# A change to a kernel

A Trainium2 kernel in Tile for eight cores. Each change is traced through the code before it is run; then its result is given, and at the end why.

## The inputs

From the reference program:

~~~python
D_MODEL = 1024
BATCH = 1
SEQ = 256
DEPTH = 2
N_MIXERS = 2
M_EXPAND = 2
M_D_INNER = M_EXPAND * D_MODEL
M_HEAD_DIM = 64
M_HEADS = M_D_INNER // M_HEAD_DIM
M_GROUPS = 8
M_HPG = M_HEADS // M_GROUPS
M_STATE = 128
M_CONV = 4
M_CHUNK = 128
M_CONV_DIM = M_D_INNER + 2 * M_GROUPS * M_STATE
M_IN_DIM = M_D_INNER + M_CONV_DIM + M_HEADS
M_NORM_GROUP = M_D_INNER // M_GROUPS
A_HEADS = D_MODEL // 128
A_HEAD_DIM = D_MODEL // A_HEADS // 2
A_V_DIM = 2 * A_HEAD_DIM
A_QK_DIM = A_HEADS * 2 * A_HEAD_DIM
A_QBLOCK = 128
FFN_DIM = ((8 * D_MODEL // 3 + 255) // 256) * 256
N_EXPERTS = 8
TOP_K = 2
EXPERT_DIM = 7 * D_MODEL // 2
MOE_BLOCK = 256
EPS = 1e-6
kernel_name = "hybrid_ssd_diffattn_moe_adaln"
~~~

## The kernel

This version passes the check below.

~~~python
import math
import concourse.bass as bass
from concourse import mybir
ALL = ("core_a", "core_b", "hbm")
BF = mybir.dt.bfloat16
F32 = mybir.dt.float32
I32 = mybir.dt.int32
ACT = mybir.ActivationFunctionType
ALU = mybir.AluOpType
AX = mybir.AxisListType
GROUPS = [list(range(8))]
EPS = 1e-6
LAMBDA_INIT = 0.8 - 0.6 * math.exp(-0.3)
NEG = -1e30
LNEXP = "natural_log_exp_and_others"
def input_shard_spec():
    return {
        "c": (None, ALL),
        "ada_w0": (ALL, None),
        "ada_w1": (ALL, None),
        "m_dt_bias": (ALL,),
        "m_a_log": (ALL,),
        "m_d_skip": (ALL,),
        "m_norm_g": (ALL,),
        "m_w_out": (ALL, None),
        "ffn_w_gate": (None, ALL),
        "ffn_w_up": (None, ALL),
        "ffn_w_down": (ALL, None),
        "a_w_o": (ALL, None),
        "moe_w_gate": (None, None, ALL),
        "moe_w_up": (None, None, ALL),
        "moe_w_down": (None, ALL, None),
    }
def kernel(tc, ins, outs):
    nc = tc.nc
    V, S, T, GP = nc.vector, nc.scalar, nc.tensor, nc.gpsimd
    out = outs[0]
    ins = {n: v[tuple(slice(None) for _ in v.shape)] for n, v in ins.items()}
    x = ins["x"][0]
    pid = nc.sync.partition_id()
    D = nc.sync.dma_start
    ES = 22528
    cst = tc.alloc_tile_pool(name="cst", bufs=1)
    ac = tc.alloc_tile_pool(name="ac", bufs=1)
    wk = tc.alloc_tile_pool(name="wk", bufs=1)
    moe = tc.alloc_tile_pool(name="moe", bufs=1)
    big = tc.alloc_tile_pool(name="big", bufs=1)
    ps = tc.alloc_tile_pool(name="ps", bufs=8, space=bass.MemoryType.PSUM)
    pools = [cst, ac, wk, moe, big, ps]
    def bump(pool, start):
        pos = [start]
        def alloc(shape, dt, name):
            n = 4 if dt in (F32, I32) else 2
            for d in shape[1:]:
                n *= d
            t = pool.tile(shape, dt, name=name, offset=pos[0])
            pos[0] += (n + 31) // 32 * 32
            return t
        alloc.pos = pos
        return alloc
    walloc = bump(big, 3 * ES)
    e1 = bump(moe, 0)
    e2 = bump(moe, 4160)
    e3 = bump(moe, 0)
    def wt(shape, nm):
        return walloc(shape, BF, nm)
    def bank(dt=F32):
        return ps.tile([128, 512 if dt == F32 else 1024], dt, name="bank", tag="bank")
    def mm(o, l, r, st, sp):
        T.matmul(o, lhsT=l, rhs=r, start=st, stop=sp)
    ET = mybir.EngineType
    reg = tc.manual_schedule(engines={ET.Activation, ET.PE, ET.DVE, ET.Pool, ET.SP})
    reg.__enter__()
    cT = cst.tile([128, 1], BF, name="cT")
    D(out=cT[:], in_=ins["c"].rearrange("o p -> p o"))
    ada0a = wt([128, 2048], "ada0a")
    xt_off = e1.pos[0]
    xt = e1([128, 2, 1024], BF, "xt")
    for i in range(2):
        D(out=xt[:, i, :], in_=x[128 * i:128 * i + 128, :])
    D(out=ada0a[:], in_=ins["ada_w0"][:, 0:2048])
    BR = (0, 64)
    brow = cst.tile([112, 128], BF, name="brow")
    D(out=brow[0:48, :], in_=ins["ada_b0"].rearrange("(a b) -> a b", b=128))
    win = ins["m_w_in"].rearrange("(k p) f -> p k f", p=128)
    w_bc = wt([128, 8, 256], "w_bc")
    w_x = wt([128, 8, 256], "w_x")
    w_z = wt([128, 8, 256], "w_z")
    prow = cst.tile([32, 128], BF, name="prow")
    V.memset(prow[:], 0.0)
    cw, cb = ins["m_conv_w"], ins["m_conv_b"]
    w_dt = cst.tile([128, 8, 4], BF, name="w_dt")
    D(out=w_dt[:], in_=win[:, :, bass.ds(pid * 4 + 6144, 4)])
    D(out=w_bc[:, :, 0:128], in_=win[:, :, bass.ds(pid * 128 + 4096, 128)])
    for b in range(2):
        D(out=prow[8 + 4 * b:12 + 4 * b, :], in_=cw[:, bass.ds(pid * 128 + 2048 + 1024 * b, 128)])
    D(out=prow[18:20, :], in_=cb[2048:4096].rearrange("(b r) -> b r", b=2)[:, bass.ds(pid * 128, 128)])
    D(out=w_bc[:, :, 128:256], in_=win[:, :, bass.ds(pid * 128 + 5120, 128)])
    D(out=prow[0:8, :], in_=cw[:, bass.ds(pid * 256, 256)].rearrange("t (j c) -> t j c", j=2))
    D(out=prow[16:18, :], in_=cb[bass.ds(pid * 256, 256)].rearrange("(j c) -> j c", j=2))
    D(out=w_x[:], in_=win[:, :, bass.ds(pid * 256 + 2048, 256)])
    hp = cst.tile([8, 2], BF, name="hp")
    for j, n in enumerate(("m_dt_bias", "m_a_log")):
        for h in range(2):
            D(out=hp[4 * h:4 * h + 4, j:j + 1], in_=ins[n].unsqueeze(1))
    D(out=w_z[:], in_=win[:, :, bass.ds(pid * 256, 256)])
    ada0b = wt([128, 4096], "ada0b")
    for q in range(2):
        D(out=ada0b[:, 2048 * q:2048 * q + 2048], in_=ins["ada_w0"][:, 2048 * q + 2048:2048 * q + 4096])
    dsk = cst.tile([128, 2], BF, name="dsk")
    w_mo = wt([128, 2, 1024], "w_mo")
    D(out=w_mo[:], in_=ins["m_w_out"].rearrange("(k p) f -> p k f", p=128))
    ada1 = wt([128, 6144], "ada1")
    for q in range(3):
        D(out=ada1[:, 2048 * q:2048 * q + 2048], in_=ins["ada_w1"][:, 2048 * q:2048 * q + 2048])
    for q in range(2):
        D(out=dsk[64 * q:64 * q + 64, :],
          in_=ins["m_d_skip"].rearrange("(j q) -> q j", q=2)[q:q + 1, :].to_broadcast([64, 2]))
    prow2 = cst.tile([32, 128], BF, name="prow2")
    V.memset(prow2[:], 0.0)
    D(out=prow2[0:2, :], in_=ins["m_norm_g"].rearrange("(a b) -> a b", b=128))
    D(out=prow2[2:3, :], in_=ins["a_subln_g"].unsqueeze(0))
    D(out=prow2[4:12, :], in_=ins["final_g"].rearrange("(a b) -> a b", b=128))
    D(out=brow[64:112, :], in_=ins["ada_b1"].rearrange("(a b) -> a b", b=128))
    xo = cst.tile([128, 2, 128], BF, name="xo")
    D(out=xo[:], in_=x.rearrange("(i p) d -> p i d", p=128)[:, :, bass.ds(pid * 128, 128)])
    w_fg = wt([128, 8, 352], "w_fg")
    w_fu = wt([128, 8, 352], "w_fu")
    for w, n in ((w_fg, "ffn_w_gate"), (w_fu, "ffn_w_up")):
        for h in range(4):
            D(out=w[:, 2 * h:2 * h + 2], in_=ins[n].rearrange("(k p) f -> p k f", p=128)[:, 2 * h:2 * h + 2])
    w_fd = wt([128, 3, 1024], "w_fd")
    for t in range(2):
        D(out=w_fd[:, t, :], in_=ins["ffn_w_down"][128 * t:128 * t + 128, :])
    D(out=w_fd[0:96, 2, :], in_=ins["ffn_w_down"][256:352, :])
    walloc.pos[0] = 5 * ES + 14336
    wqkv = ins["a_w_qkv"].rearrange("(k p) f -> p k f", p=128)
    w_qkv = wt([128, 3, 8, 128], "w_qkv")
    w_o = wt([128, 1024], "w_o")
    D(out=w_o[:], in_=ins["a_w_o"])
    wro = cst.tile([128, 8], BF, name="wro")
    D(out=wro[:], in_=ins["moe_w_router"][bass.ds(pid * 128, 128), :])
    lamv = cst.tile([128, 4, 64], BF, name="lamv")
    for j, n in enumerate(["a_lam_q1", "a_lam_k1", "a_lam_q2", "a_lam_k2"]):
        D(out=lamv[:, j, :], in_=ins[n].unsqueeze(0).to_broadcast([128, 64]))
    wes, wds = [], []
    for e in range(8):
        o = (e % 6) * ES
        wes.append(big.tile([128, 8, 896], BF, name=f"we{e}", offset=o))
        wds.append(big.tile([128, 4, 1024], BF, name=f"wd{e}", offset=o + 14336))
    def load_expert(e):
        mg = ins["moe_w_gate"][e].rearrange("(k p) f -> p k f", p=128)
        mu = ins["moe_w_up"][e].rearrange("(k p) f -> p k f", p=128)
        md = ins["moe_w_down"][e]
        n = 1 if e < 5 else 2
        for k in range(0, 8, n):
            D(out=wes[e][:, k:k + n, 0:448], in_=mg[:, k:k + n, :])
            D(out=wes[e][:, k:k + n, 448:896], in_=mu[:, k:k + n, :])
        n = 512 * n
        for t in range(3):
            for c in range(0, 1024, n):
                D(out=wds[e][:, t, c:c + n], in_=md[128 * t:128 * t + 128, c:c + n])
        GP.memset(wds[e][64:128, 3, :], 0.0)
        D(out=wds[e][0:64, 3, :], in_=md[384:448, :])
    ev0 = e1([128, 8, 16], F32, "evm0")
    mods_cc = tc.collective(replica_groups=GROUPS, shared_outs=[ev0[:]], sems=1)
    cc0 = mods_cc.__enter__()
    iob = cst.tile([128, 512], BF, name="iob")
    GP.iota(iob[:], pattern=[[1, 512]], base=-255, channel_multiplier=0, allow_small_or_imprecise_dtypes=True)
    ident = cst.tile([128, 128], BF, name="ident")
    V.memset(ident[:], 0.0)
    GP.affine_select(out=ident[:], in_=ident[:], compare_op=ALU.not_equal, fill=1.0, base=0,
                     pattern=[[-1, 128]], channel_multiplier=1)
    identf = cst.tile([128, 128], F32, name="identf")
    V.tensor_copy(identf[:], ident[:])
    ones = cst.tile([128, 128], BF, name="ones")
    V.memset(ones[:], 1.0)
    onesf = cst.tile([128, 128], F32, name="onesf")
    V.memset(onesf[:], 1.0)
    mneg = cst.tile([128, 128], BF, name="mneg")
    V.memset(mneg[:], 0.0)
    GP.affine_select(out=mneg[:], in_=mneg[:], compare_op=ALU.is_ge, fill=NEG, base=0,
                     pattern=[[1, 128]], channel_multiplier=-1)
    mcau = cst.tile([128, 128], BF, name="mcau")
    V.memset(mcau[:], 0.0)
    GP.affine_select(out=mcau[:], in_=mcau[:], compare_op=ALU.is_ge, fill=NEG, base=0,
                     pattern=[[-1, 128]], channel_multiplier=1)
    epst = cst.tile([128, 1], F32, name="epst")
    V.memset(epst[:], EPS)
    onet = cst.tile([128, 1], F32, name="onet")
    V.memset(onet[:], 1.0)
    sgn = cst.tile([8, 1], F32, name="sgn")
    V.memset(sgn[:], 1.0)
    V.memset(sgn[0:4, :], -1.0)
    A3 = e1([96, 256], BF, "A3")
    V.memset(A3[:], 0.0)
    on8s = e1([8, 256], F32, "on8s")
    V.memset(on8s[:], 1.0)
    selc = cst.tile([96, 8], BF, name="selc")
    GP.tensor_tensor(selc[:], ident[0:96, 0:8], ident[0:96, 32:40], ALU.add)
    GP.tensor_tensor(selc[:], selc[:], ident[0:96, 64:72], ALU.add)
    sel3 = e1([96, 4, 128], BF, "sel3")
    GP.tensor_copy(sel3[:], selc[:, 0:4].unsqueeze(2).to_broadcast([96, 4, 128]))
    nsel3 = e1([96, 4, 256], BF, "nsel3")
    GP.tensor_copy(nsel3[:], selc[:, 4:8].unsqueeze(2).to_broadcast([96, 4, 256]))
    selb = e1([32, 4, 256], BF, "selb")
    V.tensor_scalar(selb[:], ident[0:32, 16:20].unsqueeze(2).to_broadcast([32, 4, 256]), 0.5, None, op0=ALU.mult)
    ltri = cst.tile([128, 128], BF, name="ltri")
    GP.affine_select(out=ltri[:], in_=ones[:], compare_op=ALU.is_gt, fill=0.0, base=0,
                     pattern=[[1, 128]], channel_multiplier=-1)
    def fill(n):
        b = bank()
        for _ in range(n):
            mm(b[:], iob[:, 0:128], iob[:], True, True)
    fill(6)
    vid = nc.vector.partition_id()
    cs = cst.tile([128, 1], F32, name="cs")
    S.activation(cs[:], cT[:], ACT.Silu)
    nc.scalar.preload_act_table_set(LNEXP)
    chl = cst.tile([128, 2], BF, name="chl")
    V.tensor_copy(chl[:, 0:1], cs[:])
    V.tensor_tensor(chl[:, 1:2], cs[:], chl[:, 0:1], ALU.subtract)
    mods = cst.tile([128, 96], F32, name="mods")
    def adaln(wsrc, ncol, part):
        pm = bank()
        for j in range(ncol):
            mm(pm[:, 2 * j:2 * j + 2], wsrc(j), chl[:], True, True)
        V.tensor_reduce(out=part, in_=pm[:, 0:2 * ncol].rearrange("p (j t) -> p j t", t=2), axis=AX.X, op=ALU.add)
    def gather_mods(part, n, nm):
        ev = e1([128, 8, n], F32, nm)
        with tc.collective(replica_groups=GROUPS, shared_outs=[ev[:]], sems=1) as cc:
            (s,) = cc.sems
            inc = cc.remote_dma_broadcast_einops(ev[:], part, remote_sem=s, repeat="R p f -> S p R f")
            cc.wait_inc(s, inc, acquire=[ev[:]])
        return ev
    def sum_mods(ev, bias, dst):
        V.tensor_reduce(out=dst, in_=ev[:].rearrange("p r j -> p j r"), axis=AX.X, op=ALU.add)
        V.tensor_tensor(dst, dst, bias, ALU.add)
    ssx = cst.tile([128, 2, 2], F32, name="ssx")
    xr_off = e1.pos[0]
    xr = e1([128, 2, 1024], BF, "xr")
    h1 = e1([128, 8, 256], BF, "h1")
    for i in range(2):
        S.activation(xr[:, i, 0:512], xt[:, i, 0:512], ACT.Square, scale=1.0 / 32, accum_out=ssx[:, i, 0:1])
        V.scalar_tensor_tensor(xr[:, i, 512:1024], xt[:, i, 512:1024], 1.0 / 1024, xt[:, i, 512:1024],
                               op0=ALU.mult, op1=ALU.mult, accum_out=ssx[:, i, 1:2])
    def rstd(o, ms):
        S.activation(o, ms, ACT.Ln, bias=epst[0:o.shape[0], :])
        S.activation(o, o, ACT.Exp, scale=-0.5)
    rx = cst.tile([128, 2], F32, name="rx")
    V.tensor_tensor(rx[:], ssx[:, :, 0], ssx[:, :, 1], ALU.add)
    rstd(rx[:], rx[:])
    part0 = cst.tile([128, 16], F32, name="part0")
    adaln(lambda j: ada0a[:, 128 * j:128 * j + 128], 16, part0[:])
    inc0 = cc0.remote_dma_broadcast_einops(ev0[:], part0[:], remote_sem=cc0.sems[0], repeat="R p f -> S p R f")
    cc0.wait_inc(cc0.sems[0], inc0, acquire=[ev0[:]])
    mods_cc.__exit__(None, None, None)
    w_dt8 = cst.tile([128, 8, 8], BF, name="w_dt8")
    for h in range(2):
        GP.tensor_copy(w_dt8[:, :, 4 * h:4 * h + 4], w_dt[:])
    pb = bank(BF)
    bcol = cst.tile([128, 96], F32, name="bcol")
    def bias_cols(l):
        T.transpose(pb[:, 48 * l:48 * l + 48], brow[BR[l]:BR[l] + 48, :], ident[BR[l]:BR[l] + 48, BR[l]:BR[l] + 48])
        V.tensor_copy(bcol[:, 48 * l:48 * l + 48], pb[:, 48 * l:48 * l + 48])
        for m in (1, 4):
            sl = bcol[:, 48 * l + 8 * m:48 * l + 8 * m + 8]
            V.tensor_scalar(sl, sl, 1.0, None, op0=ALU.add)
    bias_cols(0)
    fill(2)
    pxs = [bank(BF) for _ in range(2)]
    for i in range(2):
        V.tensor_scalar(xr[:, i, :], xt[:, i, :], rx[:, i:i + 1], None, op0=ALU.mult)
        for k in range(8):
            T.transpose(pxs[k // 4][:, 256 * (k % 4) + 128 * i:256 * (k % 4) + 128 * i + 128],
                        xr[:, i, 128 * k:128 * k + 128], ident[:])
    fill(4)
    px = bank(BF)
    T.transpose(px[:, 0:32], prow[:], ident[0:32, 0:32])
    pcol = cst.tile([128, 32], F32, name="pcol")
    sum_mods(ev0, bcol[:, 0:16], mods[:, 0:16])
    V.tensor_copy(pcol[:], px[:, 0:32])
    for k in (0, 4, 1, 5, 2, 6, 3, 7):
        o = pxs[k // 4][:, 256 * (k % 4):256 * (k % 4) + 256]
        if k < 4:
            V.tensor_scalar(h1[:, k, :], o, mods[:, 8 + k:9 + k], mods[:, k:k + 1], op0=ALU.mult, op1=ALU.add)
        else:
            S.activation(h1[:, k, :], o, ACT.Identity, bias=mods[:, k:k + 1], scale=mods[:, 8 + k:9 + k])
    hpf = cst.tile([8, 2], F32, name="hpf")
    V.tensor_copy(hpf[:], hp[:])
    aneg = cst.tile([8, 1], F32, name="aneg")
    S.activation(aneg[:], hpf[:, 1:2], ACT.Exp)
    V.tensor_tensor(aneg[:], aneg[:], sgn[:], ALU.mult)
    pdt = bank()
    for n, k in enumerate((0, 4, 1, 5, 2, 6, 3, 7)):
        mm(pdt[0:8, 0:256], w_dt8[:, k, :], h1[:, k, :], n == 0, n == 7)
    pcs = e1([128, 4, 256], BF, "pcs")
    lhs = {0: lambda k: w_x[:, k, 0:128], 1: lambda k: w_x[:, k, 128:256],
           2: lambda k: w_bc[:, k, 0:128], 3: lambda k: w_bc[:, k, 128:256]}
    au = e1([8, 256], F32, "au")
    u = e1([8, 256], F32, "u")
    V.tensor_scalar(u[:], pdt[0:8, 0:256], hpf[:, 0:1], None, op0=ALU.add)
    V.scalar_tensor_tensor(au[:], u[:], -1.0, u[:], op0=ALU.mult, op1=ALU.min)
    dgc = e1([128, 4, 4, 128], BF, "dgc")
    for j in (2, 3, 0, 1):
        for t in range(4):
            c = 2 * t + j if j < 2 else 4 * j + t
            (GP if t < 2 else V).tensor_scalar(dgc[:, j, t, :], ident[:], pcol[:, c:c + 1], 0.5, op0=ALU.mult, op1=ALU.mult)
    S.activation(au[:], au[:], ACT.Exp)
    S.activation(au[:], au[:], ACT.Ln, bias=onet[0:8, :])
    dt8 = e1([8, 256], F32, "dt8")
    V.scalar_tensor_tensor(dt8[:], u[:], 0.0, au[:], op0=ALU.max, op1=ALU.add)
    dta = e1([8, 256], F32, "dta")
    V.tensor_scalar(dta[:], dt8[:], aneg[:], None, op0=ALU.mult)
    A8 = e1([8, 256], F32, "A8")
    V.tensor_tensor_scan(A8[:], on8s[:], dta[:], 0.0, op0=ALU.mult, op1=ALU.add)
    V.tensor_copy(A3[0:8, :], A8[:])
    r1 = e1([8, 256], F32, "r1")
    V.tensor_tensor(r1[:], A8[:], A3[0:8, :], ALU.subtract)
    mid = e1([8, 256], BF, "mid")
    V.tensor_copy(mid[:], r1[:])
    V.tensor_copy(A3[32:40, :], mid[:])
    V.tensor_tensor(A3[64:72, :], r1[:], mid[:], ALU.subtract)
    dskf = cst.tile([128, 2], F32, name="dskf")
    GP.tensor_copy(dskf[:], dsk[:])
    dgk = moe.tile([128, 2, 128], BF, name="dgk", offset=xt_off + 2048)
    for j in range(2):
        GP.tensor_scalar(dgk[:, j, :], ident[:], dskf[:, j:j + 1], None, op0=ALU.mult)
    w_mg = e1([128, 2, 1024], BF, "w_mg")
    cvo = e1([128, 4, 256], BF, "cvo")
    zs = e1([128, 2, 256], F32, "zs")
    def proj(j):
        pc = bank()
        for k in range(8):
            mm(pc[:, 0:256], lhs[j](k), h1[:, k, :], k == 0, k == 7)
        S.copy(pcs[:, j, :], pc[:, 0:256])
    def conv(j):
        pc = bank()
        for t in (3, 2, 1, 0):
            d = 3 - t
            mm(pc[:, d:256], dgc[:, j, t, :], pcs[:, j, 0:256 - d], t == 3, False)
        mm(pc[:, 0:256], prow[:], selb[:, j, :], False, True)
        th = moe.tile([128, 256], F32, name=f"th{j}", offset=xt_off + 1024 * (j % 2))
        S.activation(th[:], pc[:, 0:256], ACT.Tanh)
        V.scalar_tensor_tensor(cvo[:, j, :], th[:], 1.0, pc[:, 0:256], op0=ALU.add, op1=ALU.mult)
    def proj_z(j):
        pc = bank()
        for k in range(8):
            mm(pc[:, 0:256], w_z[:, k, 128 * j:128 * j + 128], h1[:, k, :], k == 0, k == 7)
        th = moe.tile([128, 256], F32, name=f"tz{j}", offset=xt_off + 1024 * j)
        S.activation(th[:], pc[:, 0:256], ACT.Tanh, scale=0.5)
        V.scalar_tensor_tensor(zs[:, j, :], th[:], 1.0, pc[:, 0:256], op0=ALU.add, op1=ALU.mult)
    proj(2)
    nc.scalar.preload_act_table_set("exp_and_others")
    proj(3)
    proj(0)
    conv(2)
    proj(1)
    conv(3)
    proj_z(0)
    conv(0)
    proj_z(1)
    conv(1)
    pT = bank()
    for i in range(2):
        T.transpose(pT[:, 8 * i:8 * i + 8], dt8[:, 128 * i:128 * i + 128], identf[0:8, 0:8])
    dtT = cst.tile([128, 2, 8], F32, name="dtT")
    V.tensor_copy(dtT[:], pT[:, 0:16].rearrange("p (i f) -> p i f", i=2))
    pS = bank()
    mm(pS[:, 0:256], cvo[:, 2, 0:128], cvo[:, 3, :], True, True)
    mm(pS[:, 256:384], cvo[:, 2, 128:256], cvo[:, 3, 128:256], True, True)
    M = moe.tile([128, 4, 384], BF, name="M", offset=xr_off + 1024)
    X = moe.tile([128, 2, 256], BF, name="X", offset=xr_off)
    dec = e1([128, 4, 384], F32, "dec")
    for h in range(4):
        pA = bank()
        mm(pA[:, 0:256], sel3[:, h, :], A3[:], True, False)
        mm(pA[:, 0:256], A3[:, 0:128], nsel3[:, h, :], False, False)
        mm(pA[:, 0:128], ident[:], mneg[:], False, True)
        mm(pA[:, 256:384], sel3[:, h, :], A3[:, 128:256], True, False)
        mm(pA[:, 256:384], A3[:, 128:256], nsel3[:, h, 0:128], False, False)
        mm(pA[:, 256:384], ident[:], mneg[:], False, True)
        S.activation(dec[:, h, :], pA[:, 0:384], ACT.Exp)
        V.tensor_tensor(M[:, h, :], dec[:, h, :], pS[:, 0:384], ALU.mult)
        if h == 1:
            pX = bank(BF)
            for i in range(2):
                for j in range(2):
                    T.transpose(pX[:, 256 * i + 128 * j:256 * i + 128 * j + 128], cvo[:, j, 128 * i:128 * i + 128], ident[:])
            for i in range(2):
                V.tensor_tensor(X[:, i, :].rearrange("p (h c) -> p h c", h=4),
                                pX[:, 256 * i:256 * i + 256].rearrange("p (h c) -> p h c", h=4),
                                dtT[:, i, 0:4].unsqueeze(2).to_broadcast([128, 4, 64]), ALU.mult)
    px2 = bank(BF)
    T.transpose(px2[:, 0:32], prow2[:], ident[0:32, 0:32])
    pcol2 = cst.tile([128, 32], F32, name="pcol2")
    V.tensor_copy(pcol2[:], px2[:, 0:32])
    for j in range(2):
        GP.tensor_scalar(w_mg[:, j, :], w_mo[:, j, :], pcol2[:, j:j + 1], 0.5, op0=ALU.mult, op1=ALU.mult)
    part1 = cst.tile([128, 80], F32, name="part1")
    adaln(lambda j: ada0b[:, 128 * j:128 * j + 128], 32, part1[:, 0:32])
    adaln(lambda j: ada1[:, 128 * j:128 * j + 128], 48, part1[:, 32:80])
    yT = e1([128, 2, 256], BF, "yT")
    sq = moe.tile([128, 2, 256], BF, name="sq", offset=xt_off)
    pYs = []
    for j in range(2):
        pY = bank()
        for hh in range(2):
            h = 2 * j + hh
            o = pY[64 * hh:64 * hh + 64, :]
            mm(o[:, 0:256], X[:, 0, 64 * h:64 * h + 64], M[:, h, 0:256], True, False)
            mm(o[:, 128:256], X[:, 1, 64 * h:64 * h + 64], M[:, h, 256:384], False, False)
        mm(pY[:, 0:256], dgk[:, j, :], cvo[:, j, :], False, True)
        pYs.append(pY)
        V.tensor_tensor(yT[:, j, :], pY[:, 0:256], zs[:, j, :], ALU.mult)
    nc.scalar.preload_act_table_set(LNEXP)
    for j in range(2):
        S.activation(sq[:, j, :], yT[:, j, :], ACT.Square, scale=0.5 / 16)
    ev1 = gather_mods(part1[:], 80, "evm1")
    pq = bank()
    for j in range(2):
        mm(pq[:, 0:256], ones[:], sq[:, j, :], j == 0, j == 1)
    Ry = e1([128, 256], F32, "Ry")
    load_expert(0)
    for j in range(3):
        for k in range(0, 8, 2):
            D(out=w_qkv[:, j, k:k + 2], in_=wqkv[:, k:k + 2, bass.ds(pid * 128 + 1024 * j, 128)])
    load_expert(1)
    rstd(Ry[:], pq[:, 0:256])
    P = ac.tile([128, 8, 256], BF, name="P", tag="P")
    for k2 in range(4):
        pp = bank()
        for kk in range(2):
            k = 2 * k2 + kk
            for j in range(2):
                mm(pp[:, 256 * kk:256 * kk + 256], w_mg[:, j, 128 * k:128 * k + 128], yT[:, j, :], j == 0, j == 1)
        V.tensor_tensor(P[:, 2 * k2:2 * k2 + 2, :], pp[:].rearrange("p (k t) -> p k t", k=2),
                        Ry[:].unsqueeze(1).to_broadcast([128, 2, 256]), ALU.mult)
    bias_cols(1)
    xd = cst.tile([128, 256], F32, name="xd")
    pxo = bank(BF)
    for i in range(2):
        T.transpose(pxo[:, 128 * i:128 * i + 128], xo[:, i, :], ident[:])
    V.tensor_copy(xd[:], pxo[:, 0:256])
    own = cst.tile([128, 13], F32, name="own")
    sum_mods(ev1, bcol[:, 16:96], mods[:, 16:96])
    V.tensor_copy(own[:, 0:12], mods[:].rearrange("p (m k) -> p k m", k=8)[:, bass.ds(vid, 1), :].rearrange("p o m -> p (o m)"))
    V.tensor_copy(own[:, 12:13], pcol2[:, 4:12][:, bass.ds(vid, 1)])
    kr = [128, 128, 96]
    def reduce_to(P, m, msg, nf=7):
        rv = wk.tile([128, 8, 256], BF, name="rv")
        with tc.collective(replica_groups=GROUPS, shared_outs=[rv[:]], sems=1) as cc:
            (s,) = cc.sems
            inc = cc.remote_dma_broadcast_einops(rv[:], P[:], remote_sem=s, rearrange="R p S f -> S p R f")
            cc.wait_inc(s, inc, acquire=[rv[:]])
        fill(nf)
        pr = bank()
        for R in range(8):
            mm(pr[:, 0:256], ident[:], rv[:, R, :], R == 0, R == 7)
        V.scalar_tensor_tensor(xd[:], pr[:, 0:256], own[:, m - 2:m - 1], xd[:], op0=ALU.mult, op1=ALU.add)
        s2 = wk.tile([128, 256], BF, name="s2")
        S.activation(s2[:], xd[:], ACT.Square, scale=1.0 / 32)
        V.tensor_scalar(msg, xd[:], own[:, m:m + 1], None, op0=ALU.mult)
        return s2
    def gather_x(m, nm, nf):
        msgf = wk.tile([128, 131], F32, name="msgx")
        V.tensor_copy(msgf[:].bitcast(BF)[:, 256:258], own[:, m - 1:m].to_broadcast([128, 2]))
        s2 = reduce_to(P, m, msgf[:].bitcast(BF)[:, 0:256])
        p2 = bank()
        for i in range(2):
            mm(p2[:, i:i + 1], s2[:, 128 * i:128 * i + 128], ones[:, 0:1], True, True)
        V.tensor_copy(msgf[:, 129:131], p2[:, 0:2])
        evf = e2([128, 8, 131], F32, nm)
        with tc.collective(replica_groups=GROUPS, shared_outs=[evf[:]], sems=1) as cc:
            (s,) = cc.sems
            inc = cc.remote_dma_broadcast_einops(evf[:], msgf[:], remote_sem=s, repeat="R p f -> S p R f")
            cc.wait_inc(s, inc, acquire=[evf[:]])
        fill(nf)
        return evf
    def rstd_rows(evf, nm):
        sm = e2([128, 2], F32, nm + "m")
        V.tensor_reduce(out=sm[:], in_=evf[:, :, 129:131].rearrange("p r i -> p i r"), axis=AX.X, op=ALU.add)
        rstd(sm[:], sm[:])
        dr = e2([128, 2, 128], F32, nm + "d")
        prs = bank()
        for i in range(2):
            V.tensor_scalar(dr[:, i, :], identf[:], sm[:, i:i + 1], None, op0=ALU.mult)
        def finish():
            for i in range(2):
                mm(prs[:, 128 * i:128 * i + 128], onesf[:], dr[:, i, :], True, True)
            Rt = e2([128, 256], F32, nm)
            S.copy(Rt[:], prs[:, 0:256])
            return Rt
        return finish
    evf = gather_x(4, "evA", 7)
    ev = evf[:].bitcast(BF)
    rows_A = rstd_rows(evf, "RtA")
    w_og = e2([128, 1024], BF, "w_og")
    GP.tensor_scalar(w_og[:], w_o[:], pcol2[:, 2:3], 1.0 - LAMBDA_INIT, op0=ALU.mult, op1=ALU.mult)
    mkc = cst.tile([128, 2, 9], BF, name="mkc")
    GP.memset(mkc[:], 0.0)
    act = e2([128, 3, 256], BF, "act")
    Rt = None
    for j, mw in enumerate(kr):
        pg = [bank(), bank()]
        for g, w in enumerate((w_fg, w_fu)):
            for k in range(8):
                mm(pg[g][0:mw, 0:257], w[:, k, 128 * j:128 * j + mw], ev[:, k, 0:257], k == 0, k == 7)
        if Rt is None:
            Rt = rows_A()
            nc.scalar.preload_act_table_set("silu_and_others")
        gu = e2([128, 2, 256], F32, f"fgu{j}")
        bf_ = cst.tile([128, 2], F32, name=f"bf{j}")
        for g in range(2):
            S.copy(bf_[0:mw, g:g + 1], pg[g][0:mw, 256:257])
        V.tensor_tensor(gu[0:mw, 0, :], pg[0][0:mw, 0:256], Rt[0:mw, :], ALU.mult)
        S.activation(gu[0:mw, 0, :], gu[0:mw, 0, :], ACT.Silu, bias=bf_[0:mw, 0:1])
        V.tensor_tensor(gu[0:mw, 1, :], pg[1][0:mw, 0:256], Rt[0:mw, :], ALU.mult)
        V.scalar_tensor_tensor(act[0:mw, j, :], gu[0:mw, 1, :], bf_[0:mw, 1:2], gu[0:mw, 0, :], op0=ALU.add, op1=ALU.mult)
    nc.scalar.preload_act_table_set(LNEXP)
    def project(lhs, rhs, K):
        P = ac.tile([128, 8, 256], BF, name="P", tag="P")
        pps = [bank() for _ in range(4)]
        for j in range(K):
            for k in range(8):
                mm(pps[k // 2][:, 256 * (k % 2):256 * (k % 2) + 256], lhs(j, k), rhs(j), j == 0 and k % 2 == 0, j == K - 1 and k % 2 == 1)
        for k2 in range(4):
            pp = pps[k2]
            o = P[:, 2 * k2:2 * k2 + 2, :]
            if k2 % 2:
                V.tensor_copy(o, pp[:].rearrange("p (k t) -> p k t", k=2))
            else:
                S.copy(o, pp[:].rearrange("p (k t) -> p k t", k=2))
        return P
    P = project(lambda j, k: w_fd[0:kr[j], j, 128 * k:128 * k + 128], lambda j: act[0:kr[j], j, :], 3)
    lam = cst.tile([128, 4], F32, name="lam")
    lp = e2([128, 2, 64], F32, "lp")
    for j in range(2):
        V.tensor_tensor(lp[:, j, :], lamv[:, 2 * j, :], lamv[:, 2 * j + 1, :], ALU.mult)
    V.tensor_reduce(out=lam[:, 0:2], in_=lp[:], axis=AX.X, op=ALU.add)
    S.activation(lam[:, 0:2], lam[:, 0:2], ACT.Exp)
    V.scalar_tensor_tensor(lam[:, 2:3], lam[:, 0:1], LAMBDA_INIT, lam[:, 1:2], op0=ALU.add, op1=ALU.subtract)
    V.tensor_scalar(lam[:, 3:4], lam[:, 2:3], -1.0, None, op0=ALU.mult)
    wrp = cst.tile([128, 8], F32, name="wrp")
    V.tensor_scalar(wrp[:], wro[:], own[:, 10:11], None, op0=ALU.mult)
    evf = gather_x(7, "evB", 8)
    ev = evf[:].bitcast(BF)
    rows_B = rstd_rows(evf, "RtB")
    for e in range(2, 6):
        load_expert(e)
    sg = moe.tile([128, 4, 256], BF, name="sg", offset=37696)
    ug = moe.tile([128, 4, 256], BF, name="ug", offset=37696 + 2048)
    GP.memset(sg[:], 0.0)
    GP.memset(ug[:], 0.0)
    pk = [bank() for _ in range(3)]
    for j in (1, 0, 2):
        for k in range(8):
            mm(pk[j][:, 0:257], w_qkv[:, j, k, :], ev[:, k, 0:257], k == 0, k == 7)
        if j == 1:
            Rt = rows_B()
    bqb = e2([128, 128], BF, "bqb")
    S.copy(bqb[:], pk[0][:, 256:257].to_broadcast([128, 128]))
    bv = cst.tile([128, 1], F32, name="bv")
    S.copy(bv[:], pk[2][:, 256:257])
    qk = e2([128, 2, 256], BF, "qk")
    V.scalar_tensor_tensor(qk[:, 1, :], pk[1][:, 0:256], 0.125, Rt[:], op0=ALU.mult, op1=ALU.mult)
    V.tensor_tensor(qk[:, 0, :], pk[0][:, 0:256], Rt[:], ALU.mult)
    psc = [[bank(), bank()], [bank(), bank()]]
    pes = [e2([128, 2, 128 * (i + 1)], BF, f"pe{i}") for i in range(2)]
    mxs = cst.tile([128, 2, 2], F32, name="mxs")
    sms = cst.tile([128, 2, 2], F32, name="sms")
    for i in (1, 0):
        W = 128 * (i + 1)
        for j in range(2):
            h = slice(64 * j, 64 * j + 64)
            o = psc[i][j][:, 0:W]
            mm(o, qk[h, 0, 128 * i:128 * i + 128], qk[h, 1, 0:W], True, False)
            mm(o, bqb[h, :], qk[h, 1, 0:W], False, False)
            mm(o[:, W - 128:W], ident[:], mcau[:], False, True)
    fill(2)
    vf = e2([128, 256], F32, "vf")
    vT = e2([128, 256], BF, "vT")
    for i in (1, 0):
        W = 128 * (i + 1)
        for j in range(2):
            V.tensor_reduce(out=mxs[:, i, j:j + 1], in_=psc[i][j][:, 0:W], axis=AX.X, op=ALU.max, negate=True)
            S.activation(pes[i][:, j, :], psc[i][j][:, 0:W], ACT.Exp, bias=mxs[:, i, j:j + 1], accum_out=sms[:, i, j:j + 1])
        if i == 1:
            V.tensor_tensor(vf[:], pk[2][:, 0:256], Rt[:], ALU.mult)
            V.tensor_scalar(vT[:], vf[:], bv[:], None, op0=ALU.add)
    pvt = bank(BF)
    for i in range(2):
        T.transpose(pvt[:, 128 * i:128 * i + 128], vT[:, 128 * i:128 * i + 128], ident[:])
    vt = e2([128, 2, 128], BF, "vt")
    V.tensor_copy(vt[:].rearrange("p i e -> p (i e)"), pvt[:, 0:256])
    rc = cst.tile([128, 2], F32, name="rc")
    epss = cst.tile([128, 2], F32, name="epss")
    ms = cst.tile([128, 2], F32, name="ms")
    oT = e2([128, 256], BF, "oT")
    pas, peTs = [None, None], [None, None]
    for i in (1, 0):
        pas[i] = bank(BF)
        for j in range(2):
            for b in range(i + 1):
                n = (i + 1) * j + b
                T.transpose(pas[i][:, 128 * n:128 * n + 128], pes[i][:, j, 128 * b:128 * b + 128], ident[:])
        peTs[i] = e2([128, 2, i + 1, 128], BF, f"peT{i}")
        dst = peTs[i][:].rearrange("p j b q -> p (j b q)")
        if i == 1:
            V.tensor_copy(dst, pas[i][:, 0:512])
        else:
            S.copy(dst, pas[i][:, 0:256])
    V.reciprocal(rc[:], sms[:, :, 1])
    V.tensor_tensor(rc[:], rc[:], sms[:, :, 0], ALU.mult)
    V.tensor_scalar(rc[:], rc[:], lam[:, 3:4], None, op0=ALU.mult)
    V.scalar_tensor_tensor(epss[:], sms[:, :, 0], EPS, sms[:, :, 0], op0=ALU.mult, op1=ALU.mult)
    pos = [None, None]
    for i in (1, 0):
        pos[i] = bank()
        for j in range(2):
            for b in range(i + 1):
                mm(pos[i][:, 128 * j:128 * j + 128], peTs[i][:, j, b, :], vt[:, b, :], b == 0, b == i)
    fill(3)
    poT = bank(BF)
    o1s = e2([128, 2, 128], F32, "o1s")
    od = e2([128, 2, 128], F32, "od")
    sqo = e2([128, 128], BF, "sqo")
    on = e2([128, 2, 128], BF, "on")
    for i in (1, 0):
        V.tensor_scalar(o1s[:, i, :], pos[i][:, 128:256], rc[:, i:i + 1], None, op0=ALU.mult)
        V.tensor_tensor(od[:, i, :], pos[i][:, 0:128], o1s[:, i, :], ALU.add)
        S.activation(sqo[:], od[:, i, :], ACT.Square, scale=128.0 ** -0.5, accum_out=ms[:, i:i + 1])
        S.activation(ms[:, i:i + 1], ms[:, i:i + 1], ACT.Ln, bias=epss[:, i:i + 1])
        S.activation(ms[:, i:i + 1], ms[:, i:i + 1], ACT.Exp, scale=-0.5)
    for i in (1, 0):
        V.tensor_scalar(on[:, i, :], od[:, i, :], ms[:, i:i + 1], None, op0=ALU.mult)
        T.transpose(poT[:, 128 * i:128 * i + 128], on[:, i, :], ident[:])
    V.tensor_copy(oT[:], poT[:, 0:256])
    P = project(lambda j, k: w_og[:, 128 * k:128 * k + 128], lambda j: oT[:], 1)
    msgf = e2([128, 154], F32, "msg")
    msg = msgf[:].bitcast(BF)
    wrof = cst.tile([128, 8], F32, name="wrof")
    V.tensor_copy(wrof[:], wro[:])
    pls = bank()
    mm(pls[:, 0:8], own[:, 9:10].to_broadcast([128, 128]), wrof[:], True, True)
    V.tensor_copy(msgf[:, 146:154], pls[:, 0:8])
    ab = wk.tile([128, 256], BF, name="ab")
    s2 = reduce_to(P, 10, ab[:])
    pm4 = bank()
    for i in range(2):
        mm(pm4[:, 9 * i:9 * i + 8], xd[:, 128 * i:128 * i + 128], wrp[:], True, True)
    pta = bank(BF)
    for i in range(2):
        T.transpose(pta[:, 128 * i:128 * i + 128], ab[:, 128 * i:128 * i + 128], ident[:])
    for i in range(2):
        mm(pm4[:, 9 * i + 8:9 * i + 9], s2[:, 128 * i:128 * i + 128], ones[:, 0:1], True, True)
    S.copy(msg[:, 0:256], pta[:, 0:256])
    V.tensor_copy(msgf[:, 128:146], pm4[:, 0:18])
    Rvf = e3([128, 8, 154], F32, "Rv")
    Rv = Rvf[:].bitcast(BF)
    with tc.collective(replica_groups=GROUPS, shared_outs=[Rvf[:]], sems=1) as cc:
        (s,) = cc.sems
        inc = cc.remote_dma_broadcast_einops(Rvf[:], msgf[:], remote_sem=s, repeat="R p f -> S p R f")
        cc.wait_inc(s, inc, acquire=[Rvf[:]])
    xtok = cst.tile([128, 256], F32, name="xtok")
    pxt = bank()
    for i in range(2):
        T.transpose(pxt[:, 128 * i:128 * i + 128], xd[:, 128 * i:128 * i + 128], identf[:])
    V.tensor_copy(xtok[:], pxt[:, 0:256])
    rows = cst.tile([128, 2, 128], F32, name="rows")
    dgf = cst.tile([128, 2, 128], F32, name="dgf")
    prw = bank()
    for n in range(2):
        V.tensor_scalar(dgf[:, n, :], identf[:], own[:, 11 + n:12 + n], None, op0=ALU.mult)
        mm(prw[:, 128 * n:128 * n + 128], onesf[:], dgf[:, n, :], True, True)
    V.tensor_copy(rows[:].rearrange("p n f -> p (n f)"), prw[:, 0:256])
    fill(7)
    sums_ = cst.tile([128, 26], F32, name="sums")
    V.tensor_reduce(out=sums_[:], in_=Rvf[:, :, 128:154].rearrange("p r f -> p f r"), axis=AX.X, op=ALU.add)
    sums = sums_[:, 0:18].rearrange("p (i f) -> p i f", i=2)
    lsh = sums_[:, 18:26]
    rt = cst.tile([128, 2], F32, name="rt")
    rstd(rt[:], sums[:, :, 8])
    hs_off = e3.pos[0]
    hS = e3([128, 2, 8, 128], BF, "hS")
    S.activation(hS[:, 0], Rv[:, :, 0:128], ACT.Copy, scale=rt[:, 0:1])
    S.activation(hS[:, 1, 0:3], Rv[:, 0:3, 128:256], ACT.Copy, scale=rt[:, 1:2])
    GP.tensor_scalar(hS[:, 1, 3:8], Rv[:, 3:8, 128:256], rt[:, 1:2], None, op0=ALU.mult)
    lg = cst.tile([128, 2, 8], F32, name="lg")
    mx8 = cst.tile([128, 2, 8], F32, name="mx8")
    for i in range(2):
        V.scalar_tensor_tensor(lg[:, i, :], sums[:, i, 0:8], rt[:, i:i + 1], lsh, op0=ALU.mult, op1=ALU.add)
    for i in range(2):
        V.max(mx8[:, i, :], lg[:, i, :])
    mk = cst.tile([128, 2, 8], BF, name="mk")
    V.tensor_tensor(mk[:], lg[:], mx8[:, :, 1:2].to_broadcast([128, 2, 8]), ALU.is_ge)
    for i in range(2):
        V.tensor_tensor_scan(mkc[:, i, 1:9], onesf[:, 0:8], mk[:, i, :], 0.0, op0=ALU.mult, op1=ALU.add)
    mkb = cst.tile([128, 2, 8], F32, name="mkb")
    V.tensor_scalar(mkb[:], mk[:], 1024.0, -1279.0, op0=ALU.mult, op1=ALU.add)
    pk4 = bank()
    o = pk4[:, 0:16].rearrange("p (i e) -> p i e", i=2)
    mm(o, ltri[:], mk[:], True, False)
    mm(pk4[:, 8:16], ones[:], mk[:, 0, :], False, False)
    for i in range(2):
        mm(o, ones[:], mkc[:, i, 0:8].unsqueeze(1).to_broadcast([128, 2, 8]), False, i == 1)
    for i in range(2):
        mm(pk4[:, 16:24], ones[:], mk[:, i, :], i == 0, i == 1)
    for i in range(2):
        mm(pk4[:, 24:32], ones[:], mkc[:, i, 0:8], i == 0, i == 1)
    sl = cst.tile([128, 2, 8], F32, name="sl")
    V.tensor_tensor(sl[:], o, mkb[:], ALU.add)
    sx = cst.tile([128, 2, 8], F32, name="sx")
    for i in range(2):
        V.max(sx[:, i, :], sl[:, i, :])
    regs = cst.tile([1, 17], I32, name="regs")
    V.tensor_scalar(regs[:, 0:8], pk4[0:1, 16:24], 1.0, 256.0, op0=ALU.max, op1=ALU.min)
    V.tensor_scalar(regs[:, 8:16], pk4[0:1, 24:32], 512.0, None, op0=ALU.min)
    o7 = cst.tile([1, 1], F32, name="o7")
    V.tensor_scalar(o7[:], pk4[0:1, 31:32], 512.0, 256.0, op0=ALU.min, op1=ALU.max)
    V.tensor_scalar(regs[:, 16:17], o7[:], 256.0, None, op0=ALU.subtract)
    Pm = e3([128, 2, 512], BF, "Pm")
    pm2 = e3([128, 2, 512], BF, "pm2")
    def one_hots(hf):
        c = slice(256 * hf, 256 * hf + 256)
        for i in range(2):
            V.tensor_scalar(Pm[:, i, c], iob[:, c], sx[:, i, 0:1], None, op0=ALU.is_equal)
            V.tensor_scalar(pm2[:, i, c], iob[:, c], sx[:, i, 1:2], None, op0=ALU.is_equal)
            V.tensor_tensor(Pm[:, i, c], Pm[:, i, c], pm2[:, i, c], ALU.add)
    one_hots(0)
    one_hots(1)
    le = cst.tile([128, 2, 8], F32, name="le")
    GP.tensor_tensor(le[:], lg[:], mx8[:, :, 0:1].to_broadcast([128, 2, 8]), ALU.subtract)
    S.activation(le[:], le[:], ACT.Exp)
    nc.scalar.preload_act_table_set("silu_and_others")
    GP.tensor_tensor(le[:], le[:], mk[:], ALU.mult)
    why = "clamped to the range on chip"
    nreg = {}
    def load_counts(et):
        _, r = nc.values_load_multi_w_load_instructions(
            regs[0:1, 0:8], engines=[et], min_val=1, max_val=256, skip_runtime_bounds_check_because=why)
        eng = {ET.PE: T, ET.Activation: S, ET.DVE: V}[et]
        for e0 in (0, 4):
            eng.move_shape([eng.shape_register(8 + e0 + e) for e in range(4)], [[(1, r[e0 + e])] for e in range(4)])
            if eng is not T:
                eng.move_shape([eng.shape_register(e0 + e) for e in range(4)], [[(1, r[e0 + e]), (256, 2)] for e in range(4)])
    load_counts(ET.PE)
    load_counts(ET.Activation)
    xg_off = e3.pos[0]
    Xg = e3([128, 8, 768], BF, "Xg")
    GP.memset(Xg[:, :, 512:768], 0.0)
    YT = e3([128, 8, 768], BF, "YT")
    Ye = moe.tile([128, 8, 256], BF, name="Ye", offset=0)
    GP.memset(Ye[:], 0.0)
    def gather(hf):
        c = slice(256 * hf, 256 * hf + 256)
        for k2 in range(4):
            pg = bank()
            for kk in range(2):
                k = 2 * k2 + kk
                for i in range(2):
                    mm(pg[:, 256 * kk:256 * kk + 256], hS[:, i, k, :], Pm[:, i, c], i == 0, i == 1)
            if k2 % 2 == 0:
                V.tensor_tensor(Xg[:, 2 * k2:2 * k2 + 2, c], pg[:].rearrange("p (k t) -> p k t", k=2),
                                mods[:, 72 + 2 * k2:74 + 2 * k2].unsqueeze(2).to_broadcast([128, 2, 256]), ALU.add)
            else:
                for k in (2 * k2, 2 * k2 + 1):
                    S.activation(Xg[:, k, c], pg[:, 256 * (k % 2):256 * (k % 2) + 256], ACT.Identity, bias=mods[:, 72 + k:73 + k])
    gather(0)
    gather(1)
    load_counts(ET.DVE)
    _, sreg = nc.values_load_multi_w_load_instructions(
        regs[0:1, 8:16], engines=[ET.DVE], min_val=0, max_val=512, skip_runtime_bounds_check_because=why)
    _, (xreg,) = nc.values_load_multi_w_load_instructions(
        regs[0:1, 16:17], engines=[ET.DVE], min_val=0, max_val=256, skip_runtime_bounds_check_because=why)
    e3.pos[0] += 4096
    aes, Xes = [], []
    for b in range(2):
        aes.append(e3([128, 4, 256], BF, f"ae{b}"))
        Xes.append(e3([128, 8, 256], BF, f"Xe{b}"))
    def take(e):
        V.tensor_copy(Xes[e % 2][:], Xg[:, :, bass.ds(sreg[e], 256)])
    def gate_up(e):
        we = wes[e]
        rT = T.shape_register(8 + e)
        Xe = Xg[:, :, 0:256] if e == 0 else Xes[e % 2][:]
        bk = [bank() for _ in range(4)]
        tiles = (3, 4, 5, 6, 0, 1, 2)
        order = [(k, m) for k in range(8) for m in range(7)] if e > 6 else [(k, m) for m in range(7) for k in range(8)]
        for k, m in order:
            o = bk[m // 2][:, 256 * (m % 2):256 * (m % 2) + 256].shape_from_register(rT)
            c = 128 * tiles[m]
            T.matmul(o, lhsT=we[:, k, c:c + 128], rhs=Xe[:, k, :].shape_from_register(rT),
                     start=k == 0 and (e < 7 or m % 2 == 0), stop=k == 7 and (e < 7 or m % 2 == 1 or m == 6))
        return [b[:].rearrange("p (m n) -> p m n", m=2) for b in bk]
    def hidden(e, b3):
        s2, s1 = S.shape_register(e), S.shape_register(8 + e)
        v2, v1 = V.shape_register(e), V.shape_register(8 + e)
        V.tensor_copy(ug[0:64, 0:2, :].shape_from_register(v2), b3[0][64:128, 0:2, :].shape_from_register(v2))
        V.tensor_copy(ug[64:128, 0, :].shape_from_register(v1), b3[0][0:64, 1, :].shape_from_register(v1))
        V.tensor_copy(ug[64:128, 1:3, :].shape_from_register(v2), b3[1][0:64, 0:2, :].shape_from_register(v2))
        V.tensor_copy(ug[0:64, 2:4, :].shape_from_register(v2), b3[1][64:128, 0:2, :].shape_from_register(v2))
        S.activation(sg[:, 0:2, :].shape_from_register(s2), b3[2].shape_from_register(s2), ACT.Silu)
        S.activation(sg[:, 2, :].shape_from_register(s1), b3[3][:, 0, :].shape_from_register(s1), ACT.Silu)
        S.activation(sg[0:64, 3, :].shape_from_register(s1), b3[0][0:64, 0, :].shape_from_register(s1), ACT.Silu)
        GP.tensor_tensor(aes[e % 2][:, 0:2], sg[:, 0:2], ug[:, 0:2], ALU.mult)
        V.tensor_tensor(aes[e % 2][:, 2:4], sg[:, 2:4], ug[:, 2:4], ALU.mult)
    def down(e):
        wd, ae = wds[e], aes[e % 2]
        rT = T.shape_register(8 + e)
        bs = [bank() for _ in range(4)]
        def acc(k, t, st, sp):
            o = bs[k // 2][:, 256 * (k % 2):256 * (k % 2) + 256].shape_from_register(rT)
            T.matmul(o, lhsT=wd[:, t, 128 * k:128 * k + 128], rhs=ae[:, t, :].shape_from_register(rT), start=st, stop=sp)
        if e == 7:
            for t in range(4):
                for k in range(8):
                    acc(k, t, t == 0 and k % 2 == 0, t == 3 and k % 2 == 1)
        for k2 in range(4):
            if e < 7:
                for k in (2 * k2, 2 * k2 + 1):
                    for t in range(4):
                        acc(k, t, t == 0, t == 3)
            eng = S if k2 % 2 == 0 else V
            r2 = eng.shape_register(e)
            dst = Ye[:, 2 * k2:2 * k2 + 2, :].shape_from_register(r2)
            src = bs[k2][:].rearrange("p (k n) -> p k n", k=2).shape_from_register(r2)
            if eng is S:
                S.activation(dst, src, ACT.Copy)
            else:
                V.tensor_copy(dst, src)
        if e < 7:
            V.tensor_copy(YT[:, :, bass.ds(sreg[e], 256)], Ye[:])
        else:
            for k in (0, 4):
                V.tensor_copy(YTb[:, k:k + 4, :][:, :, bass.ds(xreg, 256)], Ye[:, k:k + 4, :])
    gs = cst.tile([128, 2], F32, name="gs")
    sgt = cst.tile([128, 2, 2], F32, name="sgt")
    eqm = cst.tile([128, 8], F32, name="eqm")
    def gate_piece(n):
        if n == 1:
            V.tensor_reduce(out=gs[:], in_=le[:], axis=AX.X, op=ALU.add)
            V.reciprocal(gs[:], gs[:])
            V.tensor_tensor(le[:], le[:], gs[:].unsqueeze(2).to_broadcast([128, 2, 8]), ALU.mult)
        elif n in (2, 3):
            i = n - 2
            for t in range(2):
                V.scalar_tensor_tensor(eqm[:], sl[:, i, :], sx[:, i, t:t + 1], le[:, i, :], op0=ALU.is_equal, op1=ALU.mult,
                                       accum_out=sgt[:, t, i:i + 1])
        elif n in (4, 5):
            i = n - 4
            V.tensor_scalar(Pm[:, i, :], iob[:], sx[:, i, 0:1], sgt[:, 0, i:i + 1], op0=ALU.is_equal, op1=ALU.mult)
            V.tensor_scalar(pm2[:, i, :], iob[:], sx[:, i, 1:2], sgt[:, 1, i:i + 1], op0=ALU.is_equal, op1=ALU.mult)
        elif n == 6:
            for i in range(2):
                V.tensor_tensor(Pm[:, i, :], Pm[:, i, :], pm2[:, i, :], ALU.add)
    PwT = moe.tile([128, 4, 256], BF, name="PwT", offset=hs_off)
    def transpose_gates():
        pt = bank(BF)
        for c in range(4):
            for i in range(2):
                T.transpose(pt[:, 256 * c + 128 * i:256 * c + 128 * i + 128], Pm[:, i, 128 * c:128 * c + 128], ident[:])
        S.copy(PwT[:].rearrange("p c t -> p (c t)"), pt[:])
    rv2a = big.tile([128, 8, 256], BF, name="rv2a", offset=3 * ES)
    rv2b = big.tile([128, 8, 256], BF, name="rv2b", offset=3 * ES + 4096)
    YTb = big.tile([128, 8, 512], BF, name="YTb", offset=4 * ES)
    def step(e):
        b3 = gate_up(e)
        if e < 7:
            take(e + 1)
        hidden(e, b3)
    for e in range(7):
        step(e)
        if e:
            down(e - 1)
            if e < 3:
                load_expert(e + 5)
        gate_piece(e)
    step(7)
    transpose_gates()
    down(6)
    y_cc = tc.collective(replica_groups=GROUPS, shared_outs=[rv2a[:], rv2b[:]], sems=2)
    cc = y_cc.__enter__()
    sa, sb = cc.sems
    ia = cc.remote_dma_broadcast_einops(rv2a[:], YT[:, :, 0:256], remote_sem=sa, rearrange="R p S f -> S p R f")
    V.tensor_copy(YTb[:, :, 0:256], YT[:, :, 256:512])
    down(7)
    nc.scalar.preload_act_table_set(LNEXP)
    ib = cc.remote_dma_broadcast_einops(rv2b[:], YTb[:, :, 0:256], remote_sem=sb, rearrange="R p S f -> S p R f")
    cc.wait_inc(sa, ia, acquire=[rv2a[:]])
    cc.wait_inc(sb, ib, acquire=[rv2b[:]])
    y_cc.__exit__(None, None, None)
    YS = moe.tile([128, 4, 128], BF, name="YS", offset=xg_off + 8192)
    for hf, rv2 in enumerate((rv2a, rv2b)):
        if hf:
            fill(4)
        pys = bank()
        for c in range(2):
            for R in range(8):
                mm(pys[:, 128 * c:128 * c + 128], rv2[:, R, 128 * c:128 * c + 128], ident[:], R == 0, R == 7)
        V.tensor_tensor(YS[:, 2 * hf:2 * hf + 2], pys[:, 0:256].rearrange("p (c d) -> p c d", c=2),
                        rows[:, 0:1, :].to_broadcast([128, 2, 128]), ALU.mult)
    po2 = bank()
    for i in range(2):
        for c in range(4):
            mm(po2[:, 128 * i:128 * i + 128], PwT[:, c, 128 * i:128 * i + 128], YS[:, c, :], c == 0, c == 3)
    V.tensor_tensor(xtok[:], xtok[:], po2[:, 0:256], ALU.add)
    mof = wk.tile([128, 130], F32, name="mo")
    mo = mof[:].bitcast(BF)
    jk = wk.tile([128, 128], BF, name="jk")
    for i in range(2):
        S.activation(jk[:], xtok[:, 128 * i:128 * i + 128], ACT.Square, scale=1.0 / 32, accum_out=mof[:, 128 + i:129 + i])
    V.tensor_tensor(mo[:, 0:256].rearrange("p (i d) -> p i d", i=2), xtok[:].rearrange("p (i d) -> p i d", i=2),
                    rows[:, 1:2, :].to_broadcast([128, 2, 128]), ALU.mult)
    Ro2f = big.tile([128, 8, 130], F32, name="Ro2", offset=2 * ES)
    Ro2 = Ro2f[:].bitcast(BF)
    with tc.collective(replica_groups=GROUPS, shared_outs=[Ro2f[:]], sems=1) as cc:
        (s,) = cc.sems
        inc = cc.remote_dma_broadcast_einops(Ro2f[:], mof[:], remote_sem=s, repeat="R p f -> S p R f")
        cc.wait_inc(s, inc, acquire=[Ro2f[:]])
    fs = cst.tile([128, 2], F32, name="fs")
    V.tensor_reduce(out=fs[:], in_=Ro2f[:, :, 128:130].rearrange("p r i -> p i r"), axis=AX.X, op=ALU.add)
    fr = cst.tile([128, 2], F32, name="fr")
    rstd(fr[:], fs[:])
    o16 = big.tile([128, 2, 8, 128], BF, name="o16", offset=2 * ES + 8192)
    S.activation(o16[:, 1, 5:8], Ro2[:, 5:8, 128:256], ACT.Copy, scale=fr[:, 1:2])
    V.tensor_scalar(o16[:, 0], Ro2[:, :, 0:128], fr[:, 0:1], None, op0=ALU.mult)
    V.tensor_scalar(o16[:, 1, 0:5], Ro2[:, 0:5, 128:256], fr[:, 1:2], None, op0=ALU.mult)
    for i in range(2):
        nc.sync.dma_start(out=out[0, 128 * i:128 * i + 128, :], in_=o16[:, i].rearrange("p r d -> p (r d)"))
    reg.__exit__(None, None, None)
    for p in reversed(pools):
        p.release()
~~~

## The check

Each version is built for the chip and then run in the instruction-level simulator with its race detector on. The run must end, and the outputs must be finite and agree with the reference within bounds. A version can fail by a data race, a semaphore race, a deadlock, NaN or inf, wrong values, a read of memory that it has not written, or a refusal by the build. The simulator fills memory that was never written with NaN and refuses most reads of bytes that still belong to an earlier tile. Tile gives a tile its slot at its first write; tiles of one tag take their slots in the order in which the code first writes them, while other ready work may be reordered; a deadlock over slots is found when the kernel is built.

## Change 1, to the kernel above

~~~diff
--- before.py
+++ after.py
@@ -662,6 +662,12 @@
         (s,) = cc.sems
         inc = cc.remote_dma_broadcast_einops(Rvf[:], msgf[:], remote_sem=s, repeat="R p f -> S p R f")
         cc.wait_inc(s, inc, acquire=[Rvf[:]])
+    xg_off = e3.pos[0]
+    Xg = e3([128, 8, 768], BF, "Xg")
+    GP.memset(Xg[:, :, 512:768], 0.0)
+    YT = e3([128, 8, 768], BF, "YT")
+    Ye = moe.tile([128, 8, 256], BF, name="Ye", offset=0)
+    GP.memset(Ye[:], 0.0)
     xtok = cst.tile([128, 256], F32, name="xtok")
     pxt = bank()
     for i in range(2):
@@ -708,6 +714,7 @@
         mm(pk4[:, 16:24], ones[:], mk[:, i, :], i == 0, i == 1)
     for i in range(2):
         mm(pk4[:, 24:32], ones[:], mkc[:, i, 0:8], i == 0, i == 1)
+    fill(4)
     sl = cst.tile([128, 2, 8], F32, name="sl")
     V.tensor_tensor(sl[:], o, mkb[:], ALU.add)
     sx = cst.tile([128, 2, 8], F32, name="sx")
@@ -725,8 +732,7 @@
         c = slice(256 * hf, 256 * hf + 256)
         for i in range(2):
             V.tensor_scalar(Pm[:, i, c], iob[:, c], sx[:, i, 0:1], None, op0=ALU.is_equal)
-            V.tensor_scalar(pm2[:, i, c], iob[:, c], sx[:, i, 1:2], None, op0=ALU.is_equal)
-            V.tensor_tensor(Pm[:, i, c], Pm[:, i, c], pm2[:, i, c], ALU.add)
+            V.scalar_tensor_tensor(Pm[:, i, c], iob[:, c], sx[:, i, 1:2], Pm[:, i, c], op0=ALU.is_equal, op1=ALU.add)
     one_hots(0)
     one_hots(1)
     le = cst.tile([128, 2, 8], F32, name="le")
@@ -746,12 +752,6 @@
                 eng.move_shape([eng.shape_register(e0 + e) for e in range(4)], [[(1, r[e0 + e]), (256, 2)] for e in range(4)])
     load_counts(ET.PE)
     load_counts(ET.Activation)
-    xg_off = e3.pos[0]
-    Xg = e3([128, 8, 768], BF, "Xg")
-    GP.memset(Xg[:, :, 512:768], 0.0)
-    YT = e3([128, 8, 768], BF, "YT")
-    Ye = moe.tile([128, 8, 256], BF, name="Ye", offset=0)
-    GP.memset(Ye[:], 0.0)
     def gather(hf):
         c = slice(256 * hf, 256 * hf + 256)
         for k2 in range(4):
@@ -798,8 +798,8 @@
         v2, v1 = V.shape_register(e), V.shape_register(8 + e)
         V.tensor_copy(ug[0:64, 0:2, :].shape_from_register(v2), b3[0][64:128, 0:2, :].shape_from_register(v2))
         V.tensor_copy(ug[64:128, 0, :].shape_from_register(v1), b3[0][0:64, 1, :].shape_from_register(v1))
-        V.tensor_copy(ug[64:128, 1:3, :].shape_from_register(v2), b3[1][0:64, 0:2, :].shape_from_register(v2))
-        V.tensor_copy(ug[0:64, 2:4, :].shape_from_register(v2), b3[1][64:128, 0:2, :].shape_from_register(v2))
+        S.activation(ug[64:128, 1:3, :].shape_from_register(s2), b3[1][0:64, 0:2, :].shape_from_register(s2), ACT.Copy)
+        S.activation(ug[0:64, 2:4, :].shape_from_register(s2), b3[1][64:128, 0:2, :].shape_from_register(s2), ACT.Copy)
         S.activation(sg[:, 0:2, :].shape_from_register(s2), b3[2].shape_from_register(s2), ACT.Silu)
         S.activation(sg[:, 2, :].shape_from_register(s1), b3[3][:, 0, :].shape_from_register(s1), ACT.Silu)
         S.activation(sg[0:64, 3, :].shape_from_register(s1), b3[0][0:64, 0, :].shape_from_register(s1), ACT.Silu)
@@ -891,9 +891,10 @@
     cc.wait_inc(sb, ib, acquire=[rv2b[:]])
     y_cc.__exit__(None, None, None)
     YS = moe.tile([128, 4, 128], BF, name="YS", offset=xg_off + 8192)
+    fill(4)
     for hf, rv2 in enumerate((rv2a, rv2b)):
         if hf:
-            fill(4)
+            fill(2)
         pys = bank()
         for c in range(2):
             for R in range(8):
~~~

### Trace

1. Hunks in order.
   - Hunk a moves `xg_off`, `Xg`, its memset, `YT`, `Ye` and `GP.memset(Ye[:], 0.0)` to just after the `Rvf` collective (pool `moe`, cursor `e3`).
   - Hunk b adds `fill(4)` after the `pk4` matmuls (tag `bank`).
   - Hunk c replaces the `pm2` compare and add with one in-place `scalar_tensor_tensor` on `Pm`.
   - Hunk d deletes the old place of hunk a's lines.
   - Hunk e moves two `ug` copies from V to S, with `s2` in place of `v2`.
   - Hunk f adds `fill(4)` before the final loop and shortens the inner fill to 2.

2. Offsets for hunks a and d. `Rv` takes 8·154·4 = 4928 bytes, 0..4928.
   - Before: `hS` 4928..9024, `Pm` ..11072, `pm2` ..13120, `Xg` 13120..25408, `YT` ..37696.
   - After: `Xg` 4928..17216, `YT` ..29504, `hS` ..33600, `Pm` ..35648, `pm2` ..37696.
   - The end is 37696 either way, so `sg` and `ug` at 37696..41792 and the later `aes`/`Xes` keep their places. The total does not change.

3. Does early `Xg` hit live `e2` tiles? It covers 4928..17216, where `evA`, `w_og`, `act` and their kind lay. Their last uses are all written above the moved lines. The memset can wait for earlier work only, so this closes.

4. Do the aliases by offset still hold? `PwT` at `hs_off` = 29504..31552 lies in `hS`, last read in `gather(1)`. `YS` at 4928+8192 = 13120..14144 lies in `Xg`, last read by `take(7)`, written above. Both follow the moved bases; closed.

5. Does `Ye` at offset 0 meet a live tile? `Ye` is 8·256·2 = 4096 bytes, 0..4096, wholly inside `Rv` 0..4928. Its first write is now `GP.memset(Ye[:], 0.0)`, directly after the collective that fills `Rvf`. Readers of `Rv` written after it:
   - `V.tensor_reduce(out=sums_[:], in_=Rvf[:, :, 128:154]...)`;
   - `S.activation(hS[:, 0], Rv[:, :, 0:128], ...)` and `S.activation(hS[:, 1, 0:3], ...)`;
   - `GP.tensor_scalar(hS[:, 1, 3:8], Rv[:, 3:8, 128:256], ...)`.
   In the old text all four stood before the memset.

6. What holds the memset? `Ye` gets its bytes at first write, and `Rv` gives them up only when all its accessors are finished. One accessor is the `GP.tensor_scalar` on `hS[:, 1, 3:8]`, on the same engine as the memset. `tc.manual_schedule(engines={... ET.Pool ...})` names Pool, so its written order stands: memset first, `tensor_scalar` later.
   The memset thus needs the release of `Rv`, and that release needs an instruction queued behind the memset. The Trainium skill's GPSIMD page says cores may start a next Pool instruction early, but each still takes instructions in order, so nothing lets the later read pass.

7. Could the other readers avoid the cycle? `sums_` feeds `rt`, which feeds the GP `tensor_scalar`. V and S could finish, but the Pool read stays behind the memset. The circle is Pool → release of `Rv` → Pool, on every schedule.
   If the release were not awaited, zeros would overwrite `Rv` before its reads, or the reads would be refused. The slot rule makes the circle the first failure.

8. Hunk b: `fill(4)` takes one of 8 `bank` slots. `prw`, `pxt` and the earlier `fill` bank have readers or writers already in order, and `pk4` keeps its own bank. Closed.

9. Hunk c: `Pm` is written first by the `is_equal`, then read and written element for element. `pm2` is first written in `gate_piece(4)` and `gate_piece(5)`, before `gate_piece(6)` reads it. Closed.

10. Hunk e: S may read PSUM and write bf16 to SBUF. `s2` is bound at the top of `hidden` and loaded by `load_counts(ET.Activation)` with the same counts as `v2`. `ug` rows 64:128 of 1:3 and 0:64 of 2:4 are disjoint from V's two writes, and both consumers (GP, V) come later. Closed.

11. Hunk f: the fills write fresh banks and only `iob` is read. Closed.

12. Weighing: only the early `Ye` memset fails. It needs the bytes of `Rv` while a reader of `Rv` waits behind it on Pool. The cycle is certain and should be found at build as a deadlock over slots; a refused read of `Rv` is the lesser alternative.

Verdict before the run: it deadlocks (chance of passing: 4 in 100).

### Result

The version deadlocked.

~~~text
concourse.bass_interp.DeadlockException: Deadlock detected!
Tile we6_202 (needed by I-1759, InstDMACopy from kernel.py::157) is waiting for a slot of tag 'offset=0 bytes=14336 bufs=1 align_bytes=32' of pool 'big' (bufs=1); all of that tag's slots are held by we0_190.
Tile Ye_1314 (needed by I-1315, InstMemset from kernel.py::670) is waiting for a slot of tag 'offset=0 bytes=4096 bufs=1 align_bytes=32' of pool 'moe' (bufs=1); live tiles on the bytes of that tag's free slots: Rv_1306.
If the tiles on a line above must be live at the same time, raise bufs= for their tag or give some of them another tag.
If tiles on the same bytes must be live at the same time, give one of them other bytes, for example with offset= or a larger ring window.
Core 0, ins I-1345, InstTensorScalarPtr from kernel.py::694 deadlocked waiting for instruction I-1315, InstMemset from kernel.py::670 to start in instruction I-1345
Core 0, ins I-1394, InstTensorTensor from kernel.py::739 deadlocked waiting for instruction I-1345, InstTensorScalarPtr from kernel.py::694 to start in instruction I-1394
Core 0, ins I-1395, InstActivation from kernel.py::740 deadlocked waiting for instruction I-1394, InstTensorTensor from kernel.py::739 to complete in instruction I-1395
Core 0, ins I-1396, InstLoadActFuncSet from kernel.py::741 deadlocked waiting for instruction I-1395, InstActivation from kernel.py::740 to start in instruction I-1396
Core 0, ins I-1397, InstTensorTensor from kernel.py::742 deadlocked waiting for instruction I-1395, InstActivation from kernel.py::740 to complete in instruction I-1397
Core 0, ins I-1397, InstTensorTensor from kernel.py::742 deadlocked waiting for instruction I-1394, InstTensorTensor from kernel.py::739 to start in instruction I-1397
Core 0, ins I-1429, InstTensorLoad from kernel.py::746 deadlocked waiting for instruction I-1396, InstLoadActFuncSet from kernel.py::741 to start in instruction I-1429
[cut]
~~~

## Trying a fix

Step 6 found it: I-1315, the `Ye_1314` memset at line 670, needs the bytes of `Rv_1306`, while its reader I-1345 at line 694 queues behind it on Pool. The `we6_202` wait is downstream. Only `Ye` must follow the `hS` reads; `Xg` starts beyond `Rv`.

~~~diff
--- before.py
+++ after.py
@@ -667,6 +667,4 @@
     GP.memset(Xg[:, :, 512:768], 0.0)
     YT = e3([128, 8, 768], BF, "YT")
-    Ye = moe.tile([128, 8, 256], BF, name="Ye", offset=0)
-    GP.memset(Ye[:], 0.0)
     xtok = cst.tile([128, 256], F32, name="xtok")
     pxt = bank()
@@ -693,4 +691,6 @@
     S.activation(hS[:, 1, 0:3], Rv[:, 0:3, 128:256], ACT.Copy, scale=rt[:, 1:2])
     GP.tensor_scalar(hS[:, 1, 3:8], Rv[:, 3:8, 128:256], rt[:, 1:2], None, op0=ALU.mult)
+    Ye = moe.tile([128, 8, 256], BF, name="Ye", offset=0)
+    GP.memset(Ye[:], 0.0)
     lg = cst.tile([128, 2, 8], F32, name="lg")
     mx8 = cst.tile([128, 2, 8], F32, name="mx8")
~~~

The `Ye` memset now follows every read of `Rv`, including the Pool read, and the two `hS` activations it may wait for need nothing from Pool behind it. `Ye` is placed by a fixed offset, so the cursor still ends at 37696. The early `Xg`, late `pm2`, in-place `Pm` update and ScalarE copies into `ug` have not yet run; their overlaps and dependencies recount cleanly, so a hidden second fault is the small remaining risk. Chance of passing: 92 in 100.

The patched version passed the check.

The pass confirms that moving the `Ye` memset behind the last read of `Rv` is enough; the patched version was not run on a chip. The patch cures the fault and keeps the early `Xg` memset, but gives up the `Ye` memset's place directly after the collective; it still stands earlier than in the kernel before the change. The old place after `load_counts(ET.Activation)` also follows those reads. Hunks b, c, e and f passed together, so this pass proves none of them alone.

## Why change 1 failed

The deciding rule is that a tile takes its slot at its first write, and that write waits for the live tiles on its bytes. It comes from the check's text and the message. Before the change, the two `Ye` lines stood after all four readers of `Rv`, so nothing that the memset waited for stood behind it in Pool's written order.

On a chip. The build stops while the instructions are being ordered, so no program exists and nothing reaches a chip.

The trace in hindsight. The forecast was right. Step 6 decided it: it named the Pool `tensor_scalar` behind the Pool memset and the release of `Rv` between them. Step 5's byte ranges and four readers recount correctly, as do step 2's offsets up to 37696. The result settles step 12's choice between a slot deadlock and a refused read. Step 7's alternative outcome, had the release not been awaited, was not run. The first run stopped before steps 8 to 11 could be tested. The patched version keeps the hunks they treat and passed, which agrees with their verdicts for the hunks taken together.

To carry over. When a tile's first write is moved earlier, list every use, read or write, of the earlier tiles on its bytes or slot that is now written after it. Check whether any of them sits behind that write on the same in-order engine, or depends through other engines on something that does.
